# A change to a kernel

A Trainium2 kernel in Tile for eight cores. Each change is traced through the code before it is run; then its result is given, and at the end why.

## The inputs

From the reference program:

~~~python
D_MODEL = 1024
BATCH = 1
SEQ = 1024
DEPTH = 2
N_MIX = 2
N_RWKV = (DEPTH + 1) // 2
N_ATTN = DEPTH // 2
N_VRES = max(N_RWKV - 1, 0)
RWKV_HEAD = 64
RWKV_HEADS = D_MODEL // RWKV_HEAD
DECAY_LORA = 64
ICLR_LORA = 64
VRES_LORA = 32
GATE_LORA = 128
GN_EPS = 64e-5
HEAD_DIM = 64
N_Q_HEADS = D_MODEL // HEAD_DIM
N_KV_HEADS = 4
GROUP = N_Q_HEADS // N_KV_HEADS
QKV_DIM = (N_Q_HEADS + 2 * N_KV_HEADS) * HEAD_DIM
WINDOW = 128
BLOCK = 128
ROPE_THETA = 500000.0
ROPE_DIM = HEAD_DIM // 4
D_FF = ((8 * D_MODEL // 3 + 255) // 256) * 256
RMS_EPS = 1e-6
kernel_name = "hybrid_rwkv7_swa_sink_swiglu_sandwich"
_drawn_inputs = setup_float32
def setup_float32(seed: int = 0) -> dict:
    key = jax.random.key(0)
    ks = iter(jax.random.split(key, 40))
    D, H, N = D_MODEL, RWKV_HEADS, RWKV_HEAD
    nrm = lambda shape, scale: scale * jax.random.normal(next(ks), shape, jnp.float32)
    return {
        "x": nrm((BATCH, SEQ, D), 1.0),
        "norm_g": 1.0 + nrm((DEPTH, 4, D), 0.05),
        "rwkv_x_mix": jax.random.uniform(next(ks), (N_RWKV, 6, D), jnp.float32),
        "rwkv_w_rkv": nrm((N_RWKV, 3, D, D), D ** -0.5),
        "rwkv_w0": jax.random.uniform(next(ks), (N_RWKV, D), jnp.float32, -6.5, -1.5),
        "rwkv_w1": nrm((N_RWKV, D, DECAY_LORA), D ** -0.5),
        "rwkv_w2": nrm((N_RWKV, DECAY_LORA, D), 0.1 * DECAY_LORA ** -0.5),
        "rwkv_a0": nrm((N_RWKV, D), 0.1),
        "rwkv_a1": nrm((N_RWKV, D, ICLR_LORA), D ** -0.5),
        "rwkv_a2": nrm((N_RWKV, ICLR_LORA, D), 0.5 * ICLR_LORA ** -0.5),
        "rwkv_v0": 1.0 + nrm((N_VRES, D), 0.1),
        "rwkv_v1": nrm((N_VRES, D, VRES_LORA), D ** -0.5),
        "rwkv_v2": nrm((N_VRES, VRES_LORA, D), 0.5 * VRES_LORA ** -0.5),
        "rwkv_g1": nrm((N_RWKV, D, GATE_LORA), D ** -0.5),
        "rwkv_g2": nrm((N_RWKV, GATE_LORA, D), GATE_LORA ** -0.5),
        "rwkv_k_k": 0.85 + nrm((N_RWKV, D), 0.05),
        "rwkv_k_a": 1.0 + nrm((N_RWKV, D), 0.05),
        "rwkv_r_k": -0.04 + nrm((N_RWKV, H, N), 0.05),
        "rwkv_lnx_w": 1.0 + nrm((N_RWKV, D), 0.05),
        "rwkv_lnx_b": nrm((N_RWKV, D), 0.02),
        "rwkv_w_o": nrm((N_RWKV, D, D), D ** -0.5),
        "attn_w_qkv": nrm((N_ATTN, D, QKV_DIM), D ** -0.5),
        "attn_b_qkv": nrm((N_ATTN, QKV_DIM), 0.02),
        "attn_sinks": nrm((N_ATTN, N_Q_HEADS), 1.0),
        "attn_w_o": nrm((N_ATTN, N_Q_HEADS * HEAD_DIM, D), (N_Q_HEADS * HEAD_DIM) ** -0.5),
        "attn_b_o": nrm((N_ATTN, D), 0.02),
        "ffn_w_gate_up": nrm((DEPTH, D, 2 * D_FF), D ** -0.5),
        "ffn_w_down": nrm((DEPTH, D_FF, D), D_FF ** -0.5),
    }
def setup_float32(seed=0):
    import zlib
    import numpy as np
    out = dict(_drawn_inputs(seed))
    spreads = {}
    factors = {'rwkv_w1': 8.0, 'rwkv_w2': 8.0, 'attn_sinks': 6.84}
    for name, (base, spread) in spreads.items():
        noise = np.random.default_rng([zlib.crc32(name.encode()), seed]).standard_normal(out[name].shape)
        drawn = base * np.exp(spread * noise) if base else spread * noise
        out[name] = __import__('jax').numpy.asarray(drawn.astype(out[name].dtype))
    for name, factor in factors.items():
        out[name] = (out[name] * factor).astype(out[name].dtype)
    return out
def setup_inputs():
    return {k: jnp.asarray(v).astype(jnp.bfloat16) for k, v in setup_float32(0).items()}
~~~

## The kernel

This version passes the check below. Parts that the changes do not touch are left out, as marked.

~~~python
import numpy as np
import ml_dtypes
import concourse.bass as bass
import concourse.tile as tile
from concourse import mybir
from concourse.kernels.custom_comms.mesh import tile_mesh_allgather_device, tile_mesh_alltoall_device
BF = mybir.dt.bfloat16
F32 = mybir.dt.float32
ACT = mybir.ActivationFunctionType
ALU = mybir.AluOpType
AX = mybir.AxisListType
GROUPS = [list(range(8))]
C8 = ("core_a", "core_b", "hbm")
P = 128
D = 1024
FF = 2816
REXP = 56
NWA = 5
NWC = 4
REF = REXP * float(np.log(2.0))
C0 = -0.5 * float(np.exp(-0.5))
def input_shard_spec():
    return {
        "rwkv_w0": (None, C8),
        "rwkv_a0": (None, C8),
        "rwkv_k_k": (None, C8),
        "rwkv_k_a": (None, C8),
        "rwkv_lnx_w": (None, C8),
        "rwkv_lnx_b": (None, C8),
        "rwkv_w2": (None, None, C8),
        "rwkv_a2": (None, None, C8),
        "rwkv_g2": (None, None, C8),
        "rwkv_r_k": (None, C8, None),
    }
def _consts():
    s = np.arange(128)[:, None]
    t = np.arange(128)[None, :]
    eye = (s == t).astype(np.float32)
    strict = -(s < t).astype(np.float32)
    incl = (s <= t).astype(np.float32)
    cols = [eye, -(2.0 ** -REXP) * eye, strict, incl, strict, incl]
    cols.append((s // 8 == t // 8).astype(np.float32))
    for b in (8, 16, 32, 64):
        cols.append(((t // b) % 2 == 1).astype(np.float32) * (s // b == t // b - 1))
    cols.append((s // 64 == t // 64).astype(np.float32))
    sm = np.ones((128, 512), np.float32)
    sm[:, ::128] = 0.0
    cols.append(sm)
    hs = np.zeros((128, 2), np.float32)
    hs[:64, 0] = 1
    hs[64:, 1] = 1
    cols.append(hs)
    return np.concatenate(cols, axis=1).astype(ml_dtypes.bfloat16)
def _shift():
    t = np.arange(128)
    out = np.zeros((128, 384), np.float32)
    out[t, t] = 1
    out[t, 128 + t] = -1
    out[t[:-1], 128 + t[1:]] = 1
    out[:, 256:384] = 1
    return out.astype(ml_dtypes.bfloat16)
def _rope():
    pos = np.arange(1024, dtype=np.float32)
    inv = (np.float32(500000.0) ** (-np.arange(0, 16, 2, dtype=np.float32) / np.float32(16.0))).astype(np.float32)
    ang = (pos[:, None] * inv[None, :]).astype(np.float32)
    c, s = np.cos(ang), np.sin(ang)
    return np.concatenate([c, c, s, s], axis=1).astype(np.float32)
def _amask():
    q = np.arange(128)[:, None]
    kj = np.arange(256)[None, :]
    rel = q + 128 - kj
    band = (rel >= 0) & (rel < 128)
    out = np.zeros((8, 128, 256), np.float32)
    for c in range(8):
        ok = band & ((c > 0) | (kj >= 128))
        out[c] = np.where(ok, 0.0, -1e30)
    return out.astype(ml_dtypes.bfloat16)
def kernel(tc, ins, outs):
    nc = tc.nc
    V, S, G, T, SY = nc.vector, nc.scalar, nc.gpsimd, nc.tensor, nc.sync
    def act(out, in_, func=ACT.Copy, **kw):
        return S.activation(out, in_, func, **kw)
    cst_d = nc.inline_tensor(_consts(), "cst_tab")
    sh_d = nc.inline_tensor(_shift(), "shift_tab")
    rope_d = nc.inline_tensor(_rope(), "rope_tab")
    pmt = np.ones((1024, 1), np.float32)
    pmt[0:128] = 0.0
    pm_d = nc.inline_tensor(pmt, "prev_tab")
    am_d = nc.inline_tensor(_amask(), "amask_tab")
    pid = SY.partition_id()
    pidv = V.partition_id()
    x = ins["x"]
    import contextlib
    es = contextlib.ExitStack()
    with es:
        cp = es.enter_context(tc.sbuf_pool(name="cp", bufs=1))
        wpA = es.enter_context(tc.sbuf_pool(name="wpA", bufs=NWA))
        psA_cm = tc.psum_pool(name="psA", bufs=4)
        psA = psA_cm.__enter__()
        pp_cm = tc.psum_pool(name="ps1", bufs=4)
        ps1 = pp_cm.__enter__()
        def pbank(dt=F32):
            return ps1.tile([P, 512 if dt == F32 else 1024], dt, name="pj", tag="pj")
        bk = {"p": psA}
        def cbank(dt=F32):
            return bk["p"].tile([P, 512 if dt == F32 else 1024], dt, name="cj", tag="cj")
        NCST = 128 * 12 + 512 + 2
        cst = cp.tile([P, NCST], BF, name="cst")
        IDN = cst[:, 0:128]
        NDG = cst[:, 128:256]
        GM = cst[:, 256:768]
        M8 = cst[:, 768:896]
        LV = {b: cst[:, 896 + 128 * i: 1024 + 128 * i] for i, b in enumerate((8, 16, 32, 64))}
        BON = cst[:, 1408:1536]
        SCM = cst[:, 1536:2048]
        HS = cst[:, 2048:2050]
        wk_cm = tc.sbuf_pool(name="wk", bufs=1)
        wk = wk_cm.__enter__()
        wa2 = wk.tile([P, 128], BF, name="wa2")
        g2 = wk.tile([P, 128], BF, name="g2")
        prf = wk.tile([P, 12], F32, name="prf")
        Sbd = [wk.tile([P, 128], BF, name=f"Sbd{c}") for c in range(8)]
        Abd = [wk.tile([P, 128], BF, name=f"Abd{c}") for c in range(8)]
        ysend = wk.tile([P, 8, 128], BF, name="ysend")
        outs_h = []
        for hf in range(2):
            outs_h.append(dict(
                bt=wk.tile([P, 512], BF, name=f"bt{hf}"),
                kt=wk.tile([P, 512], BF, name=f"kt{hf}"), ar=wk.tile([P, 4, 2, 128], BF, name=f"ar{hf}"),
                gt=wk.tile([P, 512], BF, name=f"gt{hf}"), bv=wk.tile([P, 512], BF, name=f"bv{hf}"),
                eC=wk.tile([P, 4], F32, name=f"eC{hf}"), pC=wk.tile([P, 4], F32, name=f"pC{hf}")))
        pre_cm = tc.sbuf_pool(name="pre", bufs=1, side="right")
        pre = pre_cm.__enter__()
        rkvT = [pre.tile([P, 8, 128], BF, name=f"rkvT{i}") for i in range(2)] + [wk.tile([P, 8, 128], BF, name="vT")]
        for hf in range(2):
            outs_h[hf]["v"] = rkvT[2][:, 4 * hf:4 * hf + 4, :].rearrange("p c t -> p (c t)")
        lor = pre.tile([P, 8, 256], BF, name="lor")
        hp_cm = tc.sbuf_pool(name="hp", bufs=1, side="right")
        hp = hp_cm.__enter__()
        xp_cm = tc.sbuf_pool(name="xp", bufs=1, side="right")
        xp = xp_cm.__enter__()
        xo = cp.tile([P, D], BF, name="xo")
        SY.dma_start(out=xo[:], in_=x[0, bass.ds(pid * 128, 128), :])
        gnt = xp.tile([P, 8], BF, name="gnt")
        S.dma_start(out=gnt[:], in_=ins["norm_g"][0, 0, :].rearrange("(p k) -> p k", k=8))
        mixt = xp.tile([P, 6, 8], BF, name="mixt")
        S.dma_start(out=mixt[:], in_=ins["rwkv_x_mix"][0].rearrange("j (p k) -> p j k", k=8))
        xpT = xp.tile([P, 8], BF, name="xpT")
        SY.dma_start(out=xpT[:], in_=x[0, bass.ds((pid * 128 + 1023) % 1024, 1), :].rearrange("o (p k) -> p (o k)", k=8))
        sht = xp.tile([P, 384], BF, name="sht")
        S.dma_start(out=sht[:], in_=sh_d[:])
        pmk = xp.tile([P, 1], F32, name="pmk")
        SY.dma_start(out=pmk[:], in_=pm_d[bass.ds(pid * 128, 128), :])
        raws = {}
        for j in (3, 4, 5):
            w_ = 128 if j == 5 else 64
            r_ = xp.tile([P, 8, w_], BF, name=f"raw{j}")
            SY.dma_start(out=r_[:], in_=ins[{3: "rwkv_w1", 4: "rwkv_a1", 5: "rwkv_g1"}[j]][0].rearrange("(p k) n -> p k n", k=8))
            raws[j] = r_
        wrkv = [None] * 3
        def ldw(j, hs, after=None):
            if wrkv[j] is None:
                wrkv[j] = wpA.tile([P, 8, D], BF, name="w", tag="w")
            src = ins["rwkv_w_rkv"][0, j].rearrange("(p k) n -> p k n", k=8)
            for h in hs:
                cs = slice(512 * h, 512 * h + 512)
                if after is not None:
                    G.tensor_copy(wrkv[j][0:1, 0, 512 * h:512 * h + 1], after)
                SY.dma_start(out=wrkv[j][:, :, cs], in_=src[:, :, cs])
        ldw(1, (0, 1))
        ldw(0, (0,))
        prm = xp.tile([P, 7], BF, name="prm")
        for i, n in enumerate(["rwkv_w0", "rwkv_a0", "rwkv_k_k", "rwkv_k_a", "rwkv_lnx_w", "rwkv_lnx_b"]):
            SY.dma_start(out=prm[:, i:i + 1], in_=ins[n].rearrange("o p -> p o"))
        SY.dma_start(out=prm[:, 6:7], in_=ins["rwkv_r_k"][0].flatten().rearrange("(p o) -> p o", o=1))
        SY.dma_start(out=cst[:, 1408:NCST], in_=cst_d[:, 1408:NCST])
        SY.dma_start(out=cst[:, 0:128], in_=cst_d[:, 0:128])
        SY.dma_start(out=wa2[0:64, :], in_=ins["rwkv_w2"][0])
        SY.dma_start(out=wa2[64:128, :], in_=ins["rwkv_a2"][0])
        gate = {"ap": None}
        def slot(pool):
            w = pool.tile([P, 8, D], BF, name="w", tag="w")
            if gate["ap"] is not None:
                G.tensor_copy(w[0:1, 0, 0:1], gate["ap"])
                G.tensor_copy(w[0:1, 0, 512:513], gate["ap"])
            return w
        def ld_rows(pool, src, r0, nt):
            w = slot(pool)
            SY.dma_start(out=w[:, 0:nt, :], in_=src[r0:r0 + nt * 128, :].rearrange("(k p) n -> p k n", p=P))
            return w
        def ld_gu(pool, l, n):
            w = slot(pool)
            wd = 512 if n < 5 else 256
            src = ins["ffn_w_gate_up"][l].rearrange("(k p) n -> p k n", k=8)
            SY.dma_start(out=w[:, :, 0:wd], in_=src[:, :, n * 512:n * 512 + wd])
            SY.dma_start(out=w[:, :, 512:512 + wd], in_=src[:, :, FF + n * 512:FF + n * 512 + wd])
            return w
        def ld_qkv(pool, c0, cn):
            w = slot(pool)
            src = ins["attn_w_qkv"][0].rearrange("(k p) n -> p k n", k=8)
            SY.dma_start(out=w[:, :, 0:cn], in_=src[:, :, c0:c0 + cn])
            return w
        jobs = [lambda p: ld_rows(p, ins["rwkv_w_o"][0], 0, 8)]
        jobs += [lambda p, n=n: ld_gu(p, 0, n) for n in range(6)]
        jobs += [lambda p, r=r, nt=nt: ld_rows(p, ins["ffn_w_down"][0], r, nt) for r, nt in ((0, 8), (1024, 8), (2048, 6))]
        jobs += [lambda p: ld_qkv(p, 1024, 512), lambda p: ld_qkv(p, 0, 1024)]
# ... lines 207 to 211 left out
        def prefetch(pool):
            if state["next"] < len(jobs):
                queue.append((jobs[state["next"]](pool), pool))
                state["next"] += 1
        freed = []
        def take():
            w, pool = queue.pop(0)
            freed.append(pool)
            return w
        def refill():
            while freed:
                prefetch(freed.pop(0))
        rb = cp.tile([P, 3], F32, name="rb")
# ... lines 225 to 227 left out
        nh = cp.tile([P, 16], F32, name="nh")
        G.memset(nh[:], -0.5)
        scr = xp.tile([P, D], BF, name="scr")
        scr2 = xp.tile([P, 8], BF, name="scr2")
        ssx = xp.tile([P, 4], F32, name="ssx")
        rsx = xp.tile([P, 2], F32, name="rsx")
        wu0 = xp.tile([P, 512], BF, name="wu0")
        V.memset(wu0[:], 0.0)
        WL = xp.tile([P, 8, 256], BF, name="WL")
        V.memset(ssx[:], 0.0)
        hb = xp.tile([P, D], BF, name="hb")
        hx = xp.tile([P, 8, 2, 128], BF, name="hx")
        mixf = xp.tile([P, 6, 8], F32, name="mixf")
        gnf = xp.tile([P, 8], F32, name="gnf")
        IDS = sht[:, 0:128]
        def scl(j, ks, eng):
            o, w_ = {3: (0, 64), 4: (64, 64), 5: (128, 128)}[j]
            for k in ks:
                if eng is S:
                    act(WL[:, k, o:o + w_], raws[j][:, k, :], ACT.Copy, scale=mixf[:, j, k:k + 1])
                else:
                    eng.tensor_scalar(WL[:, k, o:o + w_], raws[j][:, k, :], mixf[:, j, k:k + 1], None, ALU.mult)
        xm, ksend = {}, {}
        def mix(j, on_pool=False):
            t_ = xp.tile([P, 8, 128], BF, name=f"xd{j}")
            m_ = (pre if j == 2 else xp).tile([P, 8, 128], BF, name=f"xm{j}")
            (G if on_pool else V).tensor_tensor(t_[:], hx[:, :, 1, :], mixt[:, j, :].unsqueeze(2).to_broadcast([P, 8, 128]), ALU.mult)
            V.tensor_tensor(m_[:], t_[:], hx[:, :, 0, :], ALU.add)
            xm[j] = m_
        def oproj_(j, nw=0, half=None):
            if j not in ksend:
                ksend[j] = (pre if j == 2 else xp).tile([P, 8, 128], BF, name=f"sd{j}")
            sd = ksend[j]
            for h in range(2) if half is None else (half,):
                pk = pbank()
                for c in range(4):
                    for k in range(8):
                        T.matmul(pk[:, c * 128:(c + 1) * 128], wrkv[j][:, k, (4 * h + c) * 128:(4 * h + c + 1) * 128], xm[j][:, k, :], start=(k == 0), stop=(k == 7))
                if h == 0:
                    for _ in range(nw):
                        T.matmul(pw0[:], wu0[:, 0:128], wu0[:], start=True, stop=True)
                (act if h == 0 or j != 1 else V.tensor_copy)(sd[:, 4 * h:4 * h + 4, :].rearrange("p c t -> p (c t)"), pk[:])
        ccm = tc.collective(replica_groups=GROUPS, shared_outs=[lor[:], rkvT[0][:], rkvT[1][:], rkvT[2][:]], sems=4)
        cc = ccm.__enter__()
        inc = {}
        def a2a(j):
            inc[j] = cc.remote_dma_broadcast_einops(rkvT[j][:], ksend[j][:], remote_sem=cc.sems[j], rearrange="R P S F -> S P R F")
        mcm = tc.manual_schedule(engines={mybir.EngineType.DVE, mybir.EngineType.Activation, mybir.EngineType.PE, mybir.EngineType.Pool})
        mcm.__enter__()
        pw0 = pbank()
# ... lines 278 to 285 left out
        sxb = xp.tile([P, 1], BF, name="sxb")
# ... lines 287 to 295 left out
        xg = xp.tile([P, 8], F32, name="xg")
# ... lines 297 to 303 left out
        for i in range(4):
# ... lines 305 to 308 left out
            if i in (0, 2):
                V.tensor_tensor(hx[:, 2 * i:2 * i + 2, :, :].rearrange("p k a t -> p k (a t)"), ph[:].rearrange("p (k f) -> p k f", k=2), gnt[:, 2 * i:2 * i + 2].unsqueeze(2).to_broadcast([P, 2, 256]), ALU.mult)
            else:
                for q in range(2):
                    k = 2 * i + q
# ... lines 314 to 318 left out
        mine = xp.tile([P, 256], BF, name="mine")
# ... lines 320 to 334 left out
        bonr = wk.tile([P, 128], BF, name="bonr")
# ... lines 336 to 343 left out
        thg = xp.tile([P, 128], BF, name="thg")
        act(thg[:], pl[1][:, 0:128], ACT.Tanh, scale=0.5)
        V.tensor_scalar(mine[:, 128:256], thg[:], 0.5, 0.5, ALU.mult, ALU.add)
        mix(0)
        inc[3] = cc.remote_dma_broadcast_einops(lor[:], mine[:], remote_sem=cc.sems[3], repeat="R p f -> S p R f")
        ldw(0, (1,), mine[0:1, 128:129])
        ldw(2, (0, 1), mine[0:1, 128:129])
        for _ in range(4):
            T.matmul(pw0[:], wu0[:, 0:128], wu0[:], start=True, stop=True)
        cc.wait_inc(cc.sems[1], inc[1], acquire=[rkvT[1][:]])
        cc.wait_inc(cc.sems[3], inc[3], acquire=[lor[:]])
        mcm.__exit__(None, None, None)
        ng8 = xp.tile([8, D], BF, name="ng8")
        SY.dma_start(out=ng8[:], in_=ins["norm_g"].rearrange("l n d -> (l n) d"))
        gT = cp.tile([P, 8, 8], F32, name="gT")
        pgT = pbank(BF)
# ... lines 360 to 365 left out
        sf0 = wk.tile([P, 64], F32, name="sf0")
        V.memset(sf0[:], 0.0)
        sb0 = wk.tile([P, 64], BF, name="sb0")
# ... lines 369 to 371 left out
        def h1(shape, dt, name, bufs=1):
            return hp.tile(shape, dt, name=name, bufs=bufs)
        H = [dict(), dict()]
        def half(j, hf):
            return rkvT[j][:, 4 * hf:4 * hf + 4, :].rearrange("p c t -> p (c t)")
        def ksqr(hf):
            ksq = h1([P, 512], BF, "ksq", 2)
            act(ksq[:], half(1, hf), ACT.Square, scale=kkp)
            H[hf]["ksq"] = ksq
        def kss(hf):
            ksq = H[hf]["ksq"]
            pss = pbank()
            for j in range(4):
                T.matmul(pss[:, 2 * j:2 * j + 2], ksq[:, j * 128:(j + 1) * 128], HS, start=True, stop=True)
            rk8 = h1([P, 8], F32, "rk8", 2)
            V.tensor_scalar(rk8[:], pss[:, 0:8], 1e-24, None, ALU.max)
            G.tensor_tensor(rk8[:], rk8[:], nh[:, 0:8], ALU.pow)
            H[hf]["rk8"] = rk8
        def rkb_(hf):
            rk8 = H[hf]["rk8"]
            rkb = h1([P, 8, 64], BF, "rkb", 2)
            V.tensor_copy(rkb[:], rk8[:].unsqueeze(2).to_broadcast([P, 8, 64]))
            H[hf]["rkb"] = rkb
        def lora(hf, fin=True):
            pz = pbank()
            T.matmul(pz[:], wa2[0:64, :], lor[0:64, 4 * hf:4 * hf + 4, 0:128], start=True, stop=True)
# ... lines 398 to 404 left out
            H[hf].update(tha=tha, lg=lg)
            if fin:
                lga(hf)
        def lga(hf):
            lg = H[hf]["lg"]
            act(lg[:], lg[:], ACT.Identity, scale=C0, bias=rb[:, 2:3])
        def scan(hf):
            lg = H[hf]["lg"]
            lc = h1([P, 512], F32, "lc", 2)
            V.tensor_tensor_scan(lc[:], SCM, lg[:], 0.0, ALU.mult, ALU.add)
            H[hf].update(lc=lc)
        def kkn_(hf):
            rkb = H[hf]["rkb"]
            prs = pbank()
            for j in range(4):
                T.matmul(prs[:, j * 128:(j + 1) * 128], rkb[:, 2 * j:2 * j + 2, :].rearrange("p a b -> p (a b)"), IDN, start=True, stop=True)
            kkn = h1([P, 512], BF, "kkn", 2)
            V.scalar_tensor_tensor(kkn[:], half(1, hf), kkp, prs[:], ALU.mult, ALU.mult)
            H[hf]["kkn"] = kkn
        def um(hf):
            tha = H[hf]["tha"]
            u_ = h1([P, 512], BF, "u_", 2)
            V.tensor_scalar(u_[:], tha[:], 0.5, 0.5, ALU.mult, ALU.add)
            m_ = h1([P, 512], BF, "m_", 2)
            V.tensor_scalar(m_[:], tha[:], kc2, kc1, ALU.mult, ALU.add)
            H[hf].update(u=u_, m=m_)
        def exps(hf):
            A = outs_h[hf]
            lc = H[hf]["lc"]
            ep = h1([P, 4, 129], BF, "ep", 2)
            G.memset(ep[:, :, 0:1], float(2.0 ** REXP))
            lc3 = lc[:].rearrange("p (c t) -> p c t", c=4)
            em = h1([P, 512], BF, "em", 2)
            act(em[:], lc[:], ACT.Exp, scale=-1.0, bias=rb[:, 1:2])
            act(ep[:, :, 1:129], lc3, ACT.Exp, bias=rb[:, 0:1])
            act(A["eC"][:], lc3[:, :, 127], ACT.Exp, bias=rb[:, 0:1])
            act(A["pC"][:], lc3[:, :, 127], ACT.Exp)
            H[hf].update(em=em, ep=ep)
        def kb(hf):
            A = outs_h[hf]
            u_, m_, kkn, em, ep = (H[hf][n] for n in ("u", "m", "kkn", "em", "ep"))
            k_ = h1([P, 512], BF, "k_", 2)
            V.tensor_tensor(k_[:], half(1, hf), m_[:], ALU.mult)
            V.tensor_tensor(u_[:], kkn[:], u_[:], ALU.mult)
            V.tensor_tensor(A["bt"][:], u_[:], em[:], ALU.mult)
            V.tensor_tensor(A["kt"][:], k_[:], em[:], ALU.mult)
            V.tensor_tensor(A["ar"][:, :, 0, :], kkn[:].rearrange("p (c t) -> p c t", c=4), ep[:, :, 0:128], ALU.mult)
            H[hf]["k"] = k_
        def arr(hf):
            V.tensor_tensor(outs_h[hf]["ar"][:, :, 1, :], rkvT[0][:, 4 * hf:4 * hf + 4, :], H[hf]["ep"][:, :, 1:129], ALU.mult)
        def bonus(hf):
            A = outs_h[hf]
            rkk = h1([P, 512], BF, "ksq", 2)
            G.tensor_tensor(rkk[:], half(0, hf), H[hf]["k"][:], ALU.mult)
            pb = pbank()
            T.matmul(pb[:], bonr[:], rkk[:], start=True, stop=True)
            V.tensor_tensor(A["bv"][:], A["v"], pb[:], ALU.mult)
            pg = pbank()
            T.matmul(pg[:], g2[:], lor[:, 4 * hf:4 * hf + 4, 128:256], start=True, stop=True)
            act(A["gt"][:], pg[:])
        idb = IDN.unsqueeze(1).to_broadcast([P, 2, 128])
        def bc2(m):
            return m.unsqueeze(1).to_broadcast([P, 2, 128])
        def flat(t_):
            n = len(t_.shape)
            return t_[:].rearrange("p a b -> p (a b)" if n == 3 else "p a b c -> p (a b c)")
        C = [dict() for _ in range(8)]
        SL = [slice(j % 4 * 128, j % 4 * 128 + 128) for j in range(8)]
        def O(j, n):
            return outs_h[j // 4][n]
        def solve(js, ck, hook=None):
            def h5():
                return ck.tile([P, 2, 128], BF, name="h5", bufs=12)
            def t4():
                return ck.tile([P, 2, 2, 128], BF, name="tt", bufs=8)
            for j in js:
                g = ck.tile([P, 2, 4, 128], BF, name="g")
# ... lines 482 to 525 left out
            for b in (8, 16, 32, 64):
                for j in js:
                    gb = ck.tile([P, 2, 128], BF, name=f"gb{b}")
                    (V if b < 32 else G).tensor_tensor(gb[:], C[j]["g"][:, :, 0, :], bc2(LV[b]), ALU.mult)
                    C[j][b] = gb
            for j in js:
                dg = ck.tile([P, 128], BF, name="dg", bufs=2)
# ... lines 533 to 538 left out
                tk = ck.tile([P, 5, 128], BF, name="tk")
# ... lines 540 to 557 left out
            for b in (8, 16, 32, 64):
# ... lines 559 to 567 left out
                for j in js:
# ... lines 569 to 571 left out
                    if b < 64:
# ... lines 573 to 576 left out
                        nc.any.tensor_copy(flat(tn), pn[:])
                    else:
                        for h in range(2):
                            T.matmul(pn[:, h * 128:(h + 1) * 128], xx[:, h, :], tt[:, h, 1, :], start=True, stop=True)
                        nc.any.tensor_copy(tn[:, :, 1, :], pn[:, 0:256].rearrange("p (h t) -> p h t", h=2))
                    C[j]["tt"] = tn
            for j in js:
# ... lines 584 to 587 left out
                wu = ck.tile([P, 2, 2, 64], BF, name="wu")
                nc.any.tensor_copy(flat(wu), pw[:, 0:256])
                C[j]["wu"] = wu
            for j in js:
# ... lines 592 to 600 left out
                zt = ck.tile([P, 128], BF, name="zt")
                V.scalar_tensor_tensor(zt[:], O(j, "ar")[:, j % 4, 1, :], float(2.0 ** -REXP), pz2[:, 0:128], ALU.mult, ALU.add)
                C[j]["zt"] = zt
        def carry(js, ck):
            for c in js:
# ... lines 606 to 615 left out
                sb = ck.tile([P, 64], BF, name="sbf")
                V.scalar_tensor_tensor(sb[:], chain["sf"][:], pC, pst[:, 0:64], ALU.mult, ALU.add)
                sf = ck.tile([P, 64], F32, name="sf")
# ... lines 619 to 623 left out
        def yout(js, ck):
            st = []
            for q in range(0, len(js), 2):
# ... lines 627 to 636 left out
                bs = ck.tile([P, 4, 6], F32, name="bs", bufs=2)
                mv = ck.tile([P, 4, 2], F32, name="mv", bufs=2)
# ... lines 639 to 642 left out
                rg = ck.tile([P, 4], F32, name="rg", bufs=2)
                V.tensor_scalar(rg[:], mv[:, :, 1], 64e-5, None, ALU.add)
                G.tensor_tensor(rg[:], rg[:], nh[:, 0:4], ALU.pow)
                yc = ck.tile([P, 4, 64], BF, name="yc", bufs=2)
                V.tensor_tensor(yc[:], py[:, 0:256].rearrange("p (a k) -> p a k", k=64), mv[:, :, 0].unsqueeze(2).to_broadcast([P, 4, 64]), ALU.subtract)
                st.append((js[q], rg, yc))
            for c, rg, yc in st:
# ... lines 650 to 653 left out
                yl = ck.tile([P, 256], BF, name="yl", bufs=2)
# ... lines 655 to 658 left out
        def wm(n):
            for _ in range(n):
                T.matmul(pw0[:], wu0[:, 0:128], wu0[:], start=True, stop=True)
        with tc.manual_schedule(engines={mybir.EngineType.PE, mybir.EngineType.Pool, mybir.EngineType.DVE, mybir.EngineType.Activation}):
            ksqr(0)
            ksqr(1)
# ... lines 665 to 675 left out
            a2a(0)
            SY.dma_start(out=cst[:, 128:1408], in_=cst_d[:, 128:1408])
            SY.dma_start(out=g2[:], in_=ins["rwkv_g2"][0])
            cc.wait_inc(cc.sems[0], inc[0], acquire=[rkvT[0][:]])
            kb(0)
            lga(1)
# ... lines 682 to 691 left out
        def vlate():
            oproj_(2, half=1)
            a2a(2)
            cc.wait_inc(cc.sems[2], inc[2], acquire=[rkvT[2][:]])
            ccm.__exit__(None, None, None)
            gate["ap"] = ksend[2][0:1, 7, 0:1]
            for _ in range(NWA):
                prefetch(wpA)
            gate["ap"] = None
            G.tensor_copy(gbc[0:1, :, 0:1], ksend[2][0:1, 4:8, 0:1])
            for i, (l, n) in enumerate(((0, 1), (0, 3), (1, 1), (1, 3))):
                SY.dma_start(out=gbc[:, i, :], in_=ins["norm_g"][l, n:n + 1, :].to_broadcast([P, D]))
        gbc = cp.tile([P, 4, D], BF, name="gbc")
        rope2 = cp.tile([P, 2, 16], F32, name="rope2")
        SY.dma_start(out=rope2[:].rearrange("p a b -> p (a b)"), in_=rope_d[bass.ds(pid * 128, 128), :])
        amask = cp.tile([P, 256], BF, name="amask")
        SY.dma_start(out=amask[:], in_=am_d[bass.ds(pid, 1), :, :].rearrange("o p f -> p (o f)"))
        sinkb = cp.tile([P, 16], BF, name="sinkb")
        SY.dma_start(out=sinkb[:], in_=ins["attn_sinks"][0:1, :].to_broadcast([P, 16]))
        ckA_cm = tc.sbuf_pool(name="ckA", bufs=4, reuse_waits="tile")
        ckA = ckA_cm.__enter__()
# ... lines 713 to 728 left out
        yT = cp.tile([P, 8, 128], BF, name="yT")
        tile_mesh_alltoall_device(tc, yT[:], ysend[:], replica_groups=GROUPS)
        ckB_cm.__exit__(None, None, None)
        ckA_cm.__exit__(None, None, None)
# ... lines 733 to 737 left out
        junk = pw_.tile([P, 512], F32, name="junk")
        def warm(n, src):
            for _ in range(n):
                T.matmul(junk[:], IDN, src, start=True, stop=True)
        def bank(dt=F32):
            return ps.tile([P, 512 if dt == F32 else 1024], dt, name="pst", tag="ps")
# ... lines 744 to 748 left out
        brow = ap_.tile([1, 1024], BF, name="brow")
        SY.dma_start(out=brow[:], in_=ins["attn_b_o"][0:1, :])
        bqk = ap_.tile([P, 1536], BF, name="bqk")
        SY.dma_start(out=bqk[:], in_=ins["attn_b_qkv"][0:1, :].to_broadcast([P, 1536]))
        one = ap_.tile([1, 128], BF, name="one")
        V.memset(one[:], 1.0)
        def post(pp, gi, xin, xinb, xname, gp):
            ss = tp2.tile([P, 2], F32, name="ss")
            sc = ap_.tile([P, D], BF, name="sc")
            for n in range(2):
                act(sc[:, n * 512:(n + 1) * 512], pp[n][:], ACT.Square, scale=1.0 / 32.0, accum_out=ss[:, n:n + 1])
            r = tp2.tile([P, 1], F32, name="rstd")
            V.tensor_scalar(r[:], ss[:, 0:1], ss[:, 1:2], 1e-6, ALU.add, ALU.add)
            G.tensor_tensor(r[:], r[:], nh[:, 0:1], ALU.pow)
            tmp = ap_.tile([P, D], BF, name="tmp")
            for n in range(2):
                cs = slice(n * 512, (n + 1) * 512)
                V.scalar_tensor_tensor(tmp[:, cs], pp[n][:], r[:], gbc[:, gi, cs], ALU.mult, ALU.mult)
            if xname is None:
                return tmp
            hTt = ap_.tile([P, 8, 128], BF, name="hTt")
            pts_ = [bank(), bank()]
            for k in range(8):
                T.matmul(pts_[k // 4][:, (k % 4) * 128:(k % 4) * 128 + 128], xinb[:, k * 128:(k + 1) * 128], IDN, start=(k % 4 == 0), stop=False, skip_group_check=True)
            warm(3, sc[:, 0:512])
            warm(2, sc[:, 512:1024])
            for n in range(2):
                pt = pts_[n]
                for i in range(4):
                    k = 4 * n + i
                    T.matmul(pt[:, i * 128:(i + 1) * 128], tmp[:, k * 128:(k + 1) * 128], IDN, start=False, stop=True, skip_group_check=True)
                if n == 0:
                    V.tensor_tensor(hTt[:, 0:4, :], pt[:].rearrange("p (k t) -> p k t", k=4), gT[:, 0:4, gp].unsqueeze(2).to_broadcast([P, 4, 128]), ALU.mult)
                else:
                    for i in range(4):
                        act(hTt[:, 4 + i, :], pt[:, i * 128:(i + 1) * 128], ACT.Copy, scale=gT[:, 4 + i, gp:gp + 1])
            xn = ap_.tile([P, D], F32, name=xname)
            V.tensor_tensor(xn[:, 0:512], tmp[:, 0:512], xin[:, 0:512], ALU.add)
            V.tensor_tensor(xn[:, 512:1024], tmp[:, 512:1024], xin[:, 512:1024], ALU.add)
            s2 = tp2.tile([P, 4], F32, name="s2")
            sc = ap_.tile([P, D], BF, name="sc")
            act(sc[:], xn[:], ACT.Square, scale=1.0 / 32.0, accum_out=s2[:, 0:1])
            V.tensor_scalar(s2[:, 0:1], s2[:, 0:1], 1e-6, None, ALU.add)
            G.tensor_tensor(s2[:, 1:2], s2[:, 0:1], nh[:, 0:1], ALU.pow)
            xb = ap_.tile([P, D], BF, name="xb")
            G.tensor_copy(xb[:], xn[:])
            return xn, xb, hTt, s2
        def ffn(hTt, s2, l, extra=None):
            fcm = tc.sbuf_pool(name=f"ff{l}", bufs=2, reuse_waits="tile")
            fp = fcm.__enter__()
            V.tensor_scalar(s2[:, 2:3], s2[:, 1:2], 0.5, None, ALU.mult)
            V.tensor_scalar(s2[:, 3:4], s2[:, 1:2], s2[:, 2:3], None, ALU.mult)
            aT = fp.tile([P, 22, 128], BF, name="aT", bufs=1)
            t2s = [None] * 6
            def tr(n):
                wd = 512 if n < 5 else 256
                pt = bank(BF)
                for i in range(wd // 128):
                    T.transpose(pt[:, i * 128:(i + 1) * 128], t2s[n][:, i * 128:(i + 1) * 128], IDN)
                act(aT[:, n * 4:n * 4 + wd // 128, :].rearrange("p a t -> p (a t)"), pt[:, 0:wd])
            for n in range(6):
                wd = 512 if n < 5 else 256
                w = take()
                pgt, pup = bank(), bank()
                for k in range(8):
                    T.matmul(pgt[:, 0:wd], hTt[:, k, :], w[:, k, 0:wd], start=(k == 0), stop=(k == 7))
                for k in range(8):
                    T.matmul(pup[:, 0:wd], hTt[:, k, :], w[:, k, 512:512 + wd], start=(k == 0), stop=(k == 7))
                if l or n < 4:
                    refill()
                th = fp.tile([P, 512], BF, name="th")
                act(th[:, 0:wd], pgt[:, 0:wd], ACT.Tanh, scale=s2[:, 2:3])
                t2 = fp.tile([P, 512], BF, name="t2", bufs=3)
                V.scalar_tensor_tensor(th[:, 0:wd], th[:, 0:wd], 1.0, pgt[:, 0:wd], ALU.add, ALU.mult)
                V.scalar_tensor_tensor(t2[:, 0:wd], th[:, 0:wd], s2[:, 3:4], pup[:, 0:wd], ALU.mult, ALU.mult)
                t2s[n] = t2
                if n > 0:
                    tr(n - 1)
            pd = [bank(), bank()]
            wd_ = [take() for _ in range(3)]
            def dn(n, ks):
                for k in ks:
                    T.matmul(pd[n][:], aT[:, k, :], wd_[k // 8][:, k % 8, n * 512:(n + 1) * 512], start=(k == 0), stop=(k == 21))
            dn(0, range(20))
            tr(5)
            dn(0, range(20, 22))
            dn(1, range(22))
            fcm.__exit__(None, None, None)
            return pd
# ... lines 838 to 843 left out
        x1, xb1, hTt, s2 = post(po, 0, xo, xo, "x1", 2)
        pd = ffn(hTt, s2, 0)
        halo_pool = freed.pop()
        x2, xb2, hTt, s2 = post(pd, 1, x1, xb1, "x2", 4)
        acm = tc.sbuf_pool(name="at", bufs=1, reuse_waits="tile")
        at = acm.__enter__()
        wq = [take(), take()]
        kk_ = at.tile([P, 4, 64], BF, name="kk_")
        qq = at.tile([P, 16, 64], BF, name="qq")
        snd = at.tile([P, 516], BF, name="snd")
        halo = slot(halo_pool)
        qT = at.tile([P, 8, 128], BF, name="qT")
        G.memset(snd[:, 256:516].rearrange("p (v e) -> p v e", e=65)[:, :, 64:65], 1.0)
        nsk = at.tile([P, 16], F32, name="nsk")
        V.tensor_scalar(nsk[:], sinkb[:], -1.0, None, ALU.mult)
        pq_ = {}
        def mm(n):
            pq = bank()
            pq_[n] = pq
            for k in range(8):
                w = wq[1][:, k, n * 512:(n + 1) * 512] if n < 2 else wq[0][:, k, 0:512]
                T.matmul(pq[:], hTt[:, k, :], w, start=(k == 0), stop=(k == 7))
        def rope_(t, nh_):
            cb = rope2[:, 0].unsqueeze(1).to_broadcast([P, nh_, 16])
            sb_ = rope2[:, 1].unsqueeze(1).to_broadcast([P, nh_, 16])
            rt = at.tile([P, 2, 8, 16], F32, name="ropet", bufs=2)
            V.tensor_tensor(rt[:, 0, 0:nh_], t[:, :, 0:16], cb, ALU.mult)
            V.tensor_tensor(rt[:, 1, 0:nh_], t[:, :, 0:16], sb_, ALU.mult)
            V.tensor_tensor(t[:, :, 0:8], rt[:, 0, 0:nh_, 0:8], rt[:, 1, 0:nh_, 8:16], ALU.subtract)
            V.tensor_tensor(t[:, :, 8:16], rt[:, 0, 0:nh_, 8:16], rt[:, 1, 0:nh_, 0:8], ALU.add)
        def qevac(n):
            for v in range(2):
                c = n * 512 + v * 256
                V.scalar_tensor_tensor(qq[:, 8 * n:8 * n + 8, :].rearrange("p (j v) e -> p v j e", v=2)[:, v], pq_[n][:, v * 256:v * 256 + 256].rearrange("p (j e) -> p j e", e=64),
                                       s2[:, 1:2], bqk[:, c:c + 256].rearrange("p (j e) -> p j e", e=64), ALU.mult, ALU.add)
            rope_(qq[:, 8 * n:8 * n + 8, :], 8)
        def trq(n):
            pqt = bank(BF)
            for i in range(4):
                T.transpose(pqt[:, i * 128:(i + 1) * 128], qq[:, 8 * n + 2 * i:8 * n + 2 * i + 2, :].rearrange("p a e -> p (a e)"), IDN)
            act(qT[:, 4 * n:4 * n + 4, :].rearrange("p a t -> p (a t)"), pqt[:, 0:512])
        prv = at.tile([P, 516], BF, name="prv")
        mxo = at.tile([P, 16], F32, name="mxo")
        mx = at.tile([P, 16], F32, name="mx")
        nm1 = at.tile([P, 16], F32, name="nm1")
        nmx = at.tile([P, 16], F32, name="nmx")
        den = at.tile([P, 16], F32, name="den")
        es_ = at.tile([P, 16], F32, name="es_")
        ob = at.tile([P, 16, 64], BF, name="ob")
        oT = at.tile([P, 8, 128], BF, name="oT")
        sb4, pes, pts4, pov = {}, {}, {}, {}
        def heads(v):
            return slice(64 * (v % 2), 64 * (v % 2) + 64), slice((v // 2) * 128, (v // 2) * 128 + 128)
        def own(v):
            hs, kc = heads(v)
            bb = [bank(), bank()]
            for d in range(2):
                T.matmul(bb[d][:], IDN, amask[:].unsqueeze(1).to_broadcast([P, 2, 256]), start=True, stop=False, skip_group_check=True)
                for i in range(2):
                    q = qT[hs, 4 * (v // 2) + 2 * d + i, :]
                    T.matmul(bb[d][:, i * 256 + 128:i * 256 + 256], q, snd[hs, kc], start=False, stop=False, skip_group_check=True)
            sb4[v] = bb
        def vmax(dst, v, a, b_):
            for d in range(2):
                V.tensor_reduce(dst[:, 4 * v + 2 * d:4 * v + 2 * d + 2], sb4[v][d][:].rearrange("p (i k) -> p i k", i=2)[:, :, a:b_], AX.X, ALU.max)
        def far(v):
            hs, kc = heads(v)
            for d in range(2):
                for i in range(2):
                    q = qT[hs, 4 * (v // 2) + 2 * d + i, :]
                    T.matmul(sb4[v][d][:, i * 256:i * 256 + 128], q, prv[hs, kc], start=False, stop=True, skip_group_check=True)
        def fmax(v):
            vs = slice(4 * v, 4 * v + 4)
            if v < 2:
                vmax(mx, v, 0, 128)
                V.scalar_tensor_tensor(nmx[:, vs], mx[:, vs], -0.125, nm1[:, vs], ALU.mult, ALU.min)
            else:
                vmax(mx, v, 0, 256)
                V.scalar_tensor_tensor(nmx[:, vs], mx[:, vs], -0.125, nsk[:, vs], ALU.mult, ALU.min)
            G.tensor_tensor(es_[:, vs], nmx[:, vs], nsk[:, vs], ALU.subtract)
        def soft(v):
            pe_ = at.tile([P, 4, 256], BF, name="pe", bufs=4)
            pes[v] = pe_
            for e in range(4):
                c = 4 * v + e
                if e == 1:
                    act(es_[:, 4 * v:4 * v + 4], es_[:, 4 * v:4 * v + 4], ACT.Exp)
                act(pe_[:, e, :], sb4[v][e // 2][:, (e % 2) * 256:(e % 2) * 256 + 256], ACT.Exp, scale=0.125, bias=nmx[:, c:c + 1])
        def tr4(v):
            pe_ = pes[v]
            ppt = bank(BF)
            for e in range(4):
                for i in range(2):
                    o = e * 256 + i * 128
                    T.transpose(ppt[:, o:o + 128], pe_[:, e, i * 128:(i + 1) * 128], IDN)
            pT = at.tile([P, 4, 256], BF, name="pT", bufs=2)
            if v < 3:
                V.tensor_copy(pT[:].rearrange("p e k -> p (e k)"), ppt[:])
            else:
                V.tensor_copy(pT[:, 0:2].rearrange("p e k -> p (e k)"), ppt[:, 0:512])
                act(pT[:, 2:4].rearrange("p e k -> p (e k)"), ppt[:, 512:1024])
            pts4[v] = pT
        def av(v):
            pT = pts4[v]
            pv = bank()
            pov[v] = pv
            o = 256 + v * 65
            for e in range(4):
                T.matmul(pv[:, e * 65:e * 65 + 65], pT[:, e, 0:128], prv[:, o:o + 65], start=True, stop=False, skip_group_check=True)
                T.matmul(pv[:, e * 65:e * 65 + 65], pT[:, e, 128:256], snd[:, o:o + 65], start=False, stop=True, skip_group_check=True)
        def fin(v):
            vs = slice(4 * v, 4 * v + 4)
            p3 = pov[v][:, 0:260].rearrange("p (h e) -> p h e", e=65)
            V.tensor_tensor(den[:, vs], p3[:, :, 64], es_[:, vs], ALU.add)
            V.reciprocal(den[:, vs], den[:, vs])
            V.tensor_tensor(ob[:, vs, :], p3[:, :, 0:64], den[:, vs].unsqueeze(2).to_broadcast([P, 4, 64]), ALU.mult)
        def tro(v):
            pot = bank(BF)
            for j in range(2):
                T.transpose(pot[:, j * 128:(j + 1) * 128], ob[:, 4 * v + 2 * j:4 * v + 2 * j + 2, :].rearrange("p a e -> p (a e)"), IDN)
            (act if v < 3 else V.tensor_copy)(oT[:, 2 * v:2 * v + 2, :].rearrange("p a t -> p (a t)"), pot[:, 0:256])
        po = []
        def oproj(v, w):
            for n in range(2):
                if v == 0:
                    po.append(bank())
                    T.matmul(po[n][:], one[:], brow[:, n * 512:(n + 1) * 512], start=True, stop=False)
                for r in (2 * v, 2 * v + 1):
                    T.matmul(po[n][:], oT[:, r, :], w[:, r, n * 512:(n + 1) * 512], start=False, stop=(r == 7))
        with tc.manual_schedule(engines={mybir.EngineType.PE, mybir.EngineType.DVE, mybir.EngineType.Activation}):
            mm(2)
            V.scalar_tensor_tensor(kk_[:].rearrange("p a e -> p (a e)"), pq_[2][:, 0:256], s2[:, 1:2], bqk[:, 1024:1280], ALU.mult, ALU.add)
            rope_(kk_[:], 4)
            mm(0)
            pkt = bank(BF)
            for b_ in range(2):
                T.transpose(pkt[:, b_ * 128:(b_ + 1) * 128], kk_[:, 2 * b_:2 * b_ + 2, :].rearrange("p a e -> p (a e)"), IDN)
            V.scalar_tensor_tensor(snd[:, 256:516].rearrange("p (v e) -> p v e", e=65)[:, :, 0:64], pq_[2][:, 256:512].rearrange("p (v e) -> p v e", e=64),
                                   s2[:, 1:2], bqk[:, 1280:1536].rearrange("p (v e) -> p v e", e=64), ALU.mult, ALU.add)
            act(snd[:, 0:256], pkt[:, 0:256])
            mm(1)
            qevac(0)
            qevac(1)
            trq(0)
            own(0)
            own(1)
            vmax(mxo, 0, 128, 256)
            vmax(mxo, 1, 128, 256)
            V.scalar_tensor_tensor(nm1[:, 0:8], mxo[:, 0:8], -0.125, nsk[:, 0:8], ALU.mult, ALU.min)
            trq(1)
            own(2)
            warm(2, qT[:, 0:4, :].rearrange("p a t -> p (a t)"))
            tile_mesh_allgather_device(tc, halo[:, :, 0:516], snd[:], "R p f -> S p R f", replica_groups=GROUPS)
            V.tensor_copy(prv[:], halo[:, bass.ds((pidv + 7) % 8, 1), 0:516].rearrange("p o f -> p (o f)"))
            gate["ap"] = prv[0:1, 0:1]
            refill()
            gate["ap"] = None
            prefetch(halo_pool)
            far(0)
            far(1)
            far(2)
            fmax(0)
            fmax(1)
            soft(0)
            fmax(2)
            own(3)
            far(3)
            soft(1)
            fmax(3)
            tr4(0)
            warm(2, pes[0][:, 0:2, :].rearrange("p a t -> p (a t)"))
            av(0)
            soft(2)
            tr4(1)
            fin(0)
            soft(3)
            warm(2, pes[1][:, 0:2, :].rearrange("p a t -> p (a t)"))
            av(1)
            tr4(2)
            tro(0)
            fin(1)
            w = take()
            oproj(0, w)
            av(2)
            tro(1)
            tr4(3)
            fin(2)
            oproj(1, w)
            av(3)
            tro(2)
            fin(3)
            oproj(2, w)
            tro(3)
            oproj(3, w)
        refill()
        acm.__exit__(None, None, None)
        x3, xb3, hTt, s2 = post(po, 2, x2, xb2, "x1", 6)
        pd = ffn(hTt, s2, 1)
        tmp = post(pd, 3, x3, None, None, None)
        xb = ap_.tile([P, D], BF, name="xb")
        V.tensor_tensor(xb[:, 0:512], tmp[:, 0:512], x3[:, 0:512], ALU.add)
        V.tensor_tensor(xb[:, 512:1024], tmp[:, 512:1024], x3[:, 512:1024], ALU.add)
        fin = slot(wpA)
        tile_mesh_allgather_device(tc, fin[:], xb[:], "R p f -> S p R f", replica_groups=GROUPS)
        SY.dma_start(out=outs[0][0].rearrange("(r p) d -> p r d", p=P), in_=fin[:])
~~~

## The check

Each version is built for the chip and then run in the instruction-level simulator with its race detector on. The run must end, and the outputs must be finite and agree with the reference within bounds. A version can fail by a data race, a semaphore race, a deadlock, NaN or inf, wrong values, a read of memory that it has not written, or a refusal by the build. The simulator fills memory that was never written with NaN and refuses most reads of bytes that still belong to an earlier tile. Tile gives a tile its slot at its first write; tiles of one tag take their slots in the order in which the code first writes them, while other ready work may be reordered; a deadlock over slots is found when the kernel is built. The race detector takes semaphore waits and drains, with what follows from them, as order. Queue order serves between TensorE's matmuls and transposes, except in the row-tile case below; on another engine it does not order a compute instruction's write after an earlier compute instruction's read, whatever the distance. It also counts as data races, when nothing orders them, two engines on one PSUM bank and 32-partition quadrant, reads included; two matmuls from different row tiles of one tiling mode into one bank and quadrant; and two Pool instructions in which different Q7 cores both read or both write the same 16 partitions, the cores being counted from each operand's start partition. A wait on an engine's compute instruction covers its earlier compute instructions. Most reads of SBUF or PSUM bytes last written under another tensor's name are refused, padding included.

## Change 1, to the kernel above

~~~diff
--- before.py
+++ after.py
@@ -3,6 +3,7 @@
 import concourse.bass as bass
 import concourse.tile as tile
 from concourse import mybir
+from concourse.replica_groups import PhysicalAddress, get_dma_mask_from_physical, logical_to_physical_core_id
 from concourse.kernels.custom_comms.mesh import tile_mesh_allgather_device, tile_mesh_alltoall_device
 BF = mybir.dt.bfloat16
 F32 = mybir.dt.float32
@@ -1041,8 +1042,20 @@
         pd = ffn(hTt, s2, 1)
         tmp = post(pd, 3, x3, None, None, None)
         xb = ap_.tile([P, D], BF, name="xb")
+        fin = slot(wpA)
         V.tensor_tensor(xb[:, 0:512], tmp[:, 0:512], x3[:, 0:512], ALU.add)
         V.tensor_tensor(xb[:, 512:1024], tmp[:, 512:1024], x3[:, 512:1024], ALU.add)
-        fin = slot(wpA)
-        tile_mesh_allgather_device(tc, fin[:], xb[:], "R p f -> S p R f", replica_groups=GROUPS)
-        SY.dma_start(out=outs[0][0].rearrange("(r p) d -> p r d", p=P), in_=fin[:])
+        with tc.collective(replica_groups=GROUPS, shared_outs=[fin[:]], sems=1) as cf:
+            for arm in tc.SwitchCoreId([mybir.EngineType.Pool], n=128):
+                rank = arm.logical % 8
+                phys = [logical_to_physical_core_id(arm.logical - rank + r, arm.node_id_4) for r in range(8)]
+                masks = [get_dma_mask_from_physical(phys[r], phys[0]) for r in range(8)]
+                if rank == 0:
+                    cf.wait_entry_barrier(synchronizes=[])
+                    cf.wait_inc(cf.sems[0], sum(m.bit_count() for m in masks[1:]), acquire=[fin[:]])
+                else:
+                    to = PhysicalAddress.from_phys(phys[0], node_id=arm.node_id_4)
+                    cf.remote_dma(fin[:, rank, :], xb[:], remote_sem=cf.sems[0], pid=to.pnc, routing_id=to.rid, dma_engine_mask=masks[rank])
+        og = outs[0][0].rearrange("(r p) d -> p r d", p=P)
+        SY.dma_start(out=og[:, 0, :], in_=xb[:])
+        SY.dma_start(out=og[:, 1:8, :], in_=fin[:, 1:8, :])
~~~

### Trace

1. The hunks, in order.
 - Hunk 1 imports `PhysicalAddress`, `get_dma_mask_from_physical` and `logical_to_physical_core_id`. It touches no memory.
 - Hunk 2a moves `fin = slot(wpA)` above the two adds into `xb`. It touches pool `wpA`, tag "w", shape [128, 8, 1024] BF.
 - Hunk 2b replaces the device all-gather of `xb` into `fin` with a collective of one semaphore. A switch on the core id runs on Pool: rank 0 waits, and ranks 1 to 7 send `xb` to rank 0's `fin[:, rank, :]`.
 - Hunk 2c replaces the one output DMA with two: row block 0 comes from `xb`, and blocks 1 to 7 come from `fin[:, 1:8, :]`.

2. Hunk 1: do the imported names meet anything local? `to`, `phys`, `masks`, `rank` and `arm` are new. `og` is used only at the end. `fin` shadows the function `fin(v)`, but the earlier version did that too, and the last call, `fin(3)`, comes before. No name is broken.

3. Hunk 2a: does the earlier `slot` write or block anything? `gate["ap"]` was set to None after `refill()` in the attention block, so `slot` issues no `G.tensor_copy`. It only names a tile. Tile gives the slot at the first write, so moving the call above two adds that touch `xb`, `tmp` and `x3` takes no slot early. The second `ffn` has already issued its `take()` calls and their matmuls. Pool `wpA` has 5 slots and `fin` has the same shape as before, so the space is unchanged. This closes.

4. What bytes does `fin` hold before the collective? `vlate` runs `for _ in range(NWA): prefetch(wpA)`, which fills all five slots by job DMAs, and later refills write weights again. `slot` returns a fresh tile over one of those slots and writes nothing. Whatever the slot is, its bytes were last written under an earlier weight tile.

5. Source `xb`: it is [128, 1024] BF, written by the two Vector adds over columns 0:512 and 512:1024. These cover the whole tile, and `cf.remote_dma(fin[:, rank, :], xb[:], ...)` reads the same 128 by 1024 elements. The shapes agree at 2 KiB per partition. The `SY` read of `xb` for block 0 is an ordinary tile read after those adds, which Tile orders. Two reads of `xb` do not conflict.

6. Rank 0, by hand. `rank = arm.logical % 8` is 0 for logical ids 0, 8, 16 and so on, so n=128 gives sixteen groups of eight. `phys` lists the eight cores of the group. `masks[1:]` has seven entries, and `cf.wait_inc` waits for the sum of their bit counts.
 - Rank 1 sends into `fin[:, 1, :]` with `masks[1]`.
 - Rank 4 sends into `fin[:, 4, :]` with `masks[4]`.
 - Rank 7 sends into `fin[:, 7, :]` with `masks[7]`.
 The Trainium skill's DMA page says each participating engine's last descriptor increments the semaphore after that engine's data. A total of one per mask bit per sender fits a wait for every share. How this builder counts a masked remote DMA is not printed, but nothing shown contradicts the sum. The wait is for the full total, so no partial set of increments can meet it.

7. Could a sender write rank 0's slot while rank 0 still reads weights there? Rank 0 calls `cf.wait_entry_barrier(synchronizes=[])`. The senders have no explicit call, so their barrier must lie inside `remote_dma`. The passing code's `cc.remote_dma_broadcast_einops` sends also print no barrier call. The interior of `remote_dma` is not printed, so this stays open without a finding. On rank 0 `acquire=[fin[:]]` stands before the output read, so blocks 1 to 7 are then received data.

8. Engine legality: the arms run on Pool, and `fin` and `xb` are both in SBUF. No PSUM operand enters. The output DMAs go from SBUF to DRAM on `SY`, with no cast and no transpose. `og[:, 0, :]` is 128 by 1024, matching `xb`; `og[:, 1:8, :]` is 128 by 7 by 1024, matching `fin[:, 1:8, :]`. The two destinations are disjoint, so they need no order between them.

9. Hunk 2c on ranks other than 0: who writes `fin[:, 1:8, :]` there? The destination of every send is `pid=to.pnc`, with `to` built from `phys[0]`. Rank 1 executes one send, which writes rank 0's memory. No line sends anything to rank 1, 4 or 7. The removed all-gather, "R p f -> S p R f", did write all eight blocks on every core, and its arrival wait went with it. In the `else` arm there is no `wait_inc` and no acquire.

10. Is the read on those ranks guarded? The two `SY.dma_start` lines stand outside both the `for arm` loop and the `with` block, with no test of rank. Core 1 therefore executes `SY.dma_start(out=og[:, 1:8, :], in_=fin[:, 1:8, :])` just as core 0 does. Its seven blocks are 14336 bytes per partition of a slot that, by step 4, still carries weights written under an earlier tile. Does `shared_outs=[fin[:]]` fill them? It names the memory for the collective; no printed transfer puts data into it on cores 1 to 7. The name `fin[:, rank, :]` in the send denotes the receiver's copy, so a build-side dependence on the tile may be satisfied while the local bytes stay old.

11. Could only core 0's result matter? That would hide wrong values in outputs of cores 1 to 7. It would not remove their read: the simulator refuses most reads of bytes last written under another tensor's name. If a byte had never been written, it would be NaN. Either way the access precedes any comparison of values.

12. Weighing: on rank 0 the exchange appears complete, and its riskiest access, the read of `fin[:, 1:8, :]`, is closed by `cf.wait_inc` with the acquire. On ranks 1 to 7 the same unguarded read meets bytes of an earlier weight tile on every schedule, because nothing writes them. Wrong output on those cores would come only after that refusal. The sender's barrier is only a possible fault. What remains uncertain is whether the collective's handling of `shared_outs` marks the bytes as owned on cores that receive nothing. The forecast is a refused read of memory still holding another tile's data.

Verdict before the run: it reads memory that it has not written, or goes out of bounds (chance of passing: 30 in 100).

### Result

The version read memory that it had not written, or went out of bounds.

~~~text
concourse.bass_interp.WorkerFailure: Worker process crashed during simulation: 3 (exit code 1), 4 (exit code 1), 5 (exit code 1), 6 (exit code 1)
Worker 3 raised RuntimeError: Attempt to read data for sbuf tensor w_3115 (id: 446) accessed memory that's potentially conflicting with
- w_2302 (line 183, id: 369)
(The other workers' errors are in this exception's `raised`, and on stderr.)
~~~

## Trying a fix

Step 10 found it: worker 3 is one of the ranks nobody sends to, so its read of `fin[:, 1:8, :]` meets w_3115 (id 446), whose slot still holds w_2302 (id 369, line 183). The read belongs in rank 0's arm, behind its `acquire`.

~~~diff
--- before.py
+++ after.py
@@ -1046,4 +1046,5 @@
         V.tensor_tensor(xb[:, 0:512], tmp[:, 0:512], x3[:, 0:512], ALU.add)
         V.tensor_tensor(xb[:, 512:1024], tmp[:, 512:1024], x3[:, 512:1024], ALU.add)
+        og = outs[0][0].rearrange("(r p) d -> p r d", p=P)
         with tc.collective(replica_groups=GROUPS, shared_outs=[fin[:]], sems=1) as cf:
             for arm in tc.SwitchCoreId([mybir.EngineType.Pool], n=128):
@@ -1054,8 +1055,7 @@
                     cf.wait_entry_barrier(synchronizes=[])
                     cf.wait_inc(cf.sems[0], sum(m.bit_count() for m in masks[1:]), acquire=[fin[:]])
+                    G.dma_start(out=og[:, 1:8, :], in_=fin[:, 1:8, :])
                 else:
                     to = PhysicalAddress.from_phys(phys[0], node_id=arm.node_id_4)
                     cf.remote_dma(fin[:, rank, :], xb[:], remote_sem=cf.sems[0], pid=to.pnc, routing_id=to.rid, dma_engine_mask=masks[rank])
-        og = outs[0][0].rearrange("(r p) d -> p r d", p=P)
         SY.dma_start(out=og[:, 0, :], in_=xb[:])
-        SY.dma_start(out=og[:, 1:8, :], in_=fin[:, 1:8, :])
~~~

Only rank 0 now reads `fin`, after the arm's own count, and ranks 1 to 7 read only `xb`. The switch runs on Pool, so the DMA is issued from Pool. No slot or byte is added. New risks are a DMA inside an arm and seven output blocks left unwritten on the other cores. The count of increments per mask bit, hidden so far, could also prove wrong. Chance of passing: 62 in 100.

The patched version passed the check.

The pass confirms that rank 0's guarded read and the counted arrivals hold in the simulator, and that the check accepts ranks 1 to 7 without blocks 1 to 7; the patched version was not run on a chip. It cures the fault: those ranks no longer read `fin`. Given up are their seven-block stores, which held no received data, and the `SY` queue for rank 0's store. Moving `og` was not tested alone.

## Why change 1 failed

The rule that decides the case is the check's: most reads of bytes last written under another tensor's name are refused, this DMA's read of `fin` among them. Before the change the all-gather filled `fin` on every core, so the output read needed no test of rank. The acquire in rank 0's arm makes later reads wait for a count; it puts no data into another core's memory. On a chip the failing version would store old weight bytes in seven row blocks on ranks 1 to 7, while rank 0's output follows from its counted arrivals (not run).

The trace in hindsight. The forecast was right. Steps 9 and 10 decided it, and they hold. Step 10's 14336 bytes per partition recounts as 7 × 1024 × 2. The message settles step 12's doubt whether `shared_outs` would mark the bytes as owned on cores that receive nothing: it does not. Step 7's doubt about the senders' entry barrier rests on the unprinted inside of `remote_dma`. The patched version has the same sends, and its pass shows no fault there in the simulator. Step 6's count of one per mask bit likewise went through in the patched version.

To carry over. When a collective that filled a buffer on every core becomes a send to one rank, check each later read of that buffer on the ranks that receive nothing: such a read must run only on the receiving rank, or its bytes must first be written under the new tile's name.
